# A change to a kernel

A Trainium2 kernel in raw Bass. Each change is traced through the code before it is run; then its result is given, and at the end why.

## The inputs

From the reference program:

~~~python
D_MODEL = 1024
BATCH = 1
SEQ = 512
DEPTH = 1
HEAD_DIM = 64
ROPE_THETA = 10000.0
RMS_EPS = 1e-6
NEG_INF = -1e30
Q_BLOCK = 64
A_HEADS = 8
IDX_HEADS = 8
IDX_DIM = 32
DSA_TOPK_MAX = 256
B_HEADS = 8
B_KV_HEADS = 2
B_GROUP = B_HEADS // B_KV_HEADS
CMP_LEN = 32
CMP_STRIDE = 16
CMP_HIDDEN = 128
SLC_LEN = 64
SLC_TOPN = 16
WINDOW = 512
N_GROUPS = 4
EXPERTS_PER_GROUP = 8
N_EXPERTS = N_GROUPS * EXPERTS_PER_GROUP
TOP_K_INNER = 2
D_EXPERT = 256
MOE_BLOCK = 256
IN_SPLITS = (A_HEADS * HEAD_DIM, HEAD_DIM, HEAD_DIM, IDX_HEADS * IDX_DIM, IDX_DIM, IDX_HEADS,
             B_HEADS * HEAD_DIM, 6 * B_KV_HEADS * HEAD_DIM, 3 * B_HEADS, D_MODEL, D_MODEL)
IN_WIDTH = sum(IN_SPLITS)
SPLIT_POINTS = tuple(int(v) for v in np.cumsum(IN_SPLITS)[:-1])
DEPTH_2 = 2
MIX_WIDTH = D_MODEL
ATT_WIDTH = MIX_WIDTH // 2
FOURIER_WIDTH = MIX_WIDTH - ATT_WIDTH
N_HEADS = 8
HEAD_DIM_2 = ATT_WIDTH // (2 * N_HEADS)
V_HEAD_DIM = 2 * HEAD_DIM_2
N_FGROUPS = 4
Q_BLOCK_2 = 128
def setup_inputs(seed=0):
    out = dict(first_inputs(seed))
    for name, value in second_inputs(seed + 1).items():
        if name != "x":
            out[name + "_2"] = value
    return out
def setup_inputs(seed=0):
    import zlib
    import numpy as np
    out = dict(_drawn_inputs(seed))
    spreads = {}
    factors = {'pe_k': 8.0,
     'b_group': 8.0,
     'b_expert': 8.0,
     'norm_final': 2.699,
     'ln_in_g_2': 5.126,
     'ln_in_b_2': 3.022,
     'subln_g_2': 38.45,
     'b_f_2': 34.529,
     'ln1_g_2': 3.953,
     'ln1_b_2': 3.587,
     'ln2_g_2': 3.871,
     'ln2_b_2': 10.131}
    for name, (base, spread) in spreads.items():
        noise = np.random.default_rng([zlib.crc32(name.encode()), seed]).standard_normal(out[name].shape)
        drawn = base * np.exp(spread * noise) if base else spread * noise
        out[name] = jnp.asarray(drawn.astype(out[name].dtype))
    for name, factor in factors.items():
        out[name] = (out[name] * factor).astype(out[name].dtype)
    return out
~~~

## The kernel

This version passes the check below. Parts that the changes do not touch are left out, as marked.

~~~python
from contextlib import ExitStack
import math
import numpy as np
import concourse.bass as bass
from concourse import mybir
F32 = mybir.dt.float32
F32R = mybir.dt.float32r
I32 = mybir.dt.int32
U32 = mybir.dt.uint32
ALU = mybir.AluOpType
ACT = mybir.ActivationFunctionType
AX = mybir.AxisListType.X
P = 128
# ... lines 14 to 26 left out
RAW = 4
HL = 3
QA, KA, VA, QI, KI, WI, QB, KVB, GB = 0, 512, 576, 640, 896, 928, 936, 1448, 2216
LINE, LINE_AT = 512, 64
class Memory:
# ... lines 32 to 35 left out
        self.pos = 0
    def place(self, dt, *dims):
# ... lines 38 to 53 left out
    def f(self, *dims):
        return self.place(F32, *dims)
    def r(self, *dims):
        return self.place(F32R, *dims)
class Chain:
    def __init__(self, e, sem, n=0):
        self.e, self.sem, self.n = e, sem, n
    def wait(self, back=0):
        if self.n > back:
            self.e.wait_ge(self.sem, self.n - back)
    def inc(self, inst):
        inst.then_inc(self.sem, 1)
# ... lines 66 to 76 stand in the diff
        for c in cols:
            for k in range(0, kt, ks):
                chunks.append((v[:, k:k + ks, c:c + cw], ks, cw))
                if k + 2 * ks <= kt:
                    twins[len(chunks) - 1] = v[:, k:k + 2 * ks, c:c + cw]
    add("proj", io["w_in"], 8, 2, range(0, 2240, 448), 448)
    add("gates", io["w_in"], 8, 4, range(2240, 4288, 256), 256)
    for c in range(0, 1024, 256):
        add("branch", io["w_br_a"], 4, 4, [c], 256)
        add("branch", io["w_br_b"], 4, 4, [c], 256)
    add("wout", io["w_out"], 8, 2, (0, 512), 512)
    for x in range(NEXP + 1):
        if x < NEXP:
            add(f"up{x}", io["w_gate_up"][x], 8, 2, [0], 512, "(p k) n -> p k n")
        if x > 0:
            add(f"down{x - 1}", io["w_down"][x - 1], 2, 1, [0], 1024, "(p k) n -> p k n")
    for l in range(2):
        for n, c in enumerate((0, 512, 1024, 256, 768, 1280, 1536, 1792)):
            add(f"mix{l}", io["w_in_2"][l], 8, 4, [c], 256)
        add(f"dft{l}", io["c_dft"], 4, 2, [0], 512)
        wo = io["w_o_2"][l].rearrange("(k p) n -> p k n", p=P)
        at[f"wo{l}"] = len(chunks)
        for c in (0, 512):
            for k in (4, 6, 0, 2):
                chunks.append((wo[:, k:k + 2, c:c + 512], 2, 512))
        at[f"gu{l}"] = len(chunks)
        for f in range(0, 2816, 256):
            add("_", io["w_gu_2"][l], 8, 4, [f], 256)
# ... lines 105 to 135 stand in the diff
            held[c] = i
            place.append((c, cells[0], 16 * landed[cells[0]]))
            i += 1
    return loads, place, landed
def halves_places(n, apart, whole):
    place, before, last, r = [], [], {}, 0
    for i in range(n):
        if i in whole:
            place.append(None)
            before.append(None)
            continue
        s = HL if i in apart else r % HL
        r += i not in apart
        place.append(s)
        before.append(last.get(s))
        last[s] = i
    return place, before
def build_program(nc, io):
    with ExitStack() as ctx:
        sems = {}
        goes_on = {
# ... lines 157 to 173 left out
            "ff_s": ("tk", 99), "ff_u": ("rq_v", 0), "ff_h": ("cv", 10), "ff_l": ("ve0", 0),
        }
        products = [("pj", 15), ("gt", 8), ("mg", 8), ("wout", 6)]
        for l in range(2):
            products += [(f"fh{l}", 1), (f"k{l}", 1), (f"wo{l}", 6), (f"fg{l}", 1), (f"dn{l}", 1)]
        for i, (name, _) in enumerate(products):
            goes_on["mm_" + name] = ("mm", sum(n for _, n in products[:i]))
        goes_on.update({"mm_gate1": ("mm_gate0", 10), "mm_up1": ("mm_up0", 11), "res_dn0": ("res_wo0", 8), "res_wo1": ("res_wo0", 26),
                        "res_dn1": ("res_wo0", 34)})
        met = {}
        def sem(name):
            name = goes_on.get(name, (name,))[0]
            if name not in sems:
                sems[name] = ctx.enter_context(nc.semaphore("s_" + name))
            return sems[name]
        def at(name, n=0):
            return sem(name), goes_on.get(name, (name, 0))[1] + n
        M = Memory(nc)
        ti = M.place(I32, 96)
        bank = [ctx.enter_context(nc.psum_tensor(f"b{i}", [P, 512], F32)) for i in range(8)]
# ... lines 194 to 209 stand in the diff
        ident = M.f(P)
        zeros = M.f(256)
        mneg = M.f(4)
        eps = M.f(4)
        raw2 = [M.f(2, 1024) for _ in range(2)]
        raw = [x[:, i, :] for x in raw2 for i in range(2)]
        DUP = [M.f(512) for _ in range(2)]
        ring0 = M.pos
        whi = [M.r(1024) for _ in range(HL)]
        wlo = [M.r(1024) for _ in range(HL)]
        FX = M.pos
        PJ = M.f(4, 2240)
# ... lines 222 to 227 left out
        BD = M.f(2, 2, 128)
# ... lines 229 to 242 left out
        M.pos = HT1
# ... lines 244 to 265 left out
        M.pos = KQ
        KS = [M.f(512) for _ in range(3)]
        QS = [M.f(512) for _ in range(2)]
        M.pos = HT1
        QS.append(M.f(512))
        sm = M.f(3, 8)
        M.pos = TM1
# ... lines 273 to 277 left out
        M.pos = OAB
        OA = (M.r(4, 512), M.r(4, 512))
        OB = (M.r(4, 512), M.r(4, 512))
        M.pos = FX
# ... lines 282 to 287 left out
        M.pos = X1E
# ... lines 289 to 292 left out
        M.pos = X1E
        XTO = [(M.r(8, 128), M.r(8, 128)) for _ in range(2)]
        ATO = (M.r(2, 128), M.r(2, 128))
        M.pos = XN0
# ... lines 297 to 301 left out
        M.pos = HT0
# ... lines 303 to 308 left out
        M.pos = HT0 + 3072
# ... lines 310 to 335 left out
        M.pos = OW0
        raw2 += [M.f(2, 1024) for _ in range(3)] + late2[0:3]
        gains = M.f(2, 1024)
        assert M.pos <= M.size
        M.pos = ring0
        raw2 += [M.f(2, 1024) for _ in range(3)] + late2[3:7] + [gains]
        assert M.pos <= FX
        raw += [x[:, i, :] for x in raw2[2:] for i in range(2)]
        M.pos = M.size - 3072
        gF, gL, bL = M.f(1024), M.f(1024), M.f(1024)
        M.pos = X1E
# ... lines 347 to 352 left out
        lamb = M.f(8)
        LPm = M.f(4, 32)
        subg = M.f(4)
# ... lines 356 to 364 stand in the diff
        M.pos = LAY
        CThi, CTlo = M.r(8, 512), M.r(8, 512)
        QT, KT = (CThi[:, 0:4, :], CTlo[:, 0:4, :]), (CThi[:, 4:8, :], CTlo[:, 4:8, :])
# ... lines 368 to 371 left out
        EE0 = M.pos
# ... lines 373 to 378 left out
        UU0 = M.pos
# ... lines 380 to 383 left out
        M.pos = PT0
        c1, wf = M.f(256), M.f(512)
        M.pos = EE0 + 2048
        C1s, wfR = (M.r(256), M.r(256)), (M.r(512), M.r(512))
        M.pos = EE0
        gO, bO = M.f(1024), M.f(1024)
# ... lines 390 to 400 stand in the diff
        SA = M.f(11, 256)
        assert M.pos <= M.size
        M.pos = XS
        whi.append(M.r(1024))
        wlo.append(M.r(1024))
        EV = DUP
        Hs = X1
        def meet(e):
            met[e] = met.get(e, 0) + 4
            e.drain().then_inc(sem("meet"), 1)
            e.wait_ge(sem("meet"), met[e])
        def view(x, i):
            _, a, b = chunks[i]
            return x[:, 0:a * b].rearrange("p (a b) -> p a b", a=a)
        def flat(x, i):
            return x[:, 0:chunks[i][1] * chunks[i][2]]
        def load_chunks(e, first, end):
# ... lines 418 to 431 stand in the diff
                    e.wait_ge(*at("w_lo", halved_by(before)))
                elif RING <= cells[0] < GAINS:
                    e.wait_ge(*at("w_used", CH["up0"]))
                elif GATED <= cells[0] < RING:
                    e.wait_ge(*at("mg_v", 40))
                elif cells[0] >= TAIL:
                    e.wait_ge(*at("w_used", CH["wout"]))
                if len(cells) == 1:
                    e.dma_start(view(raw[cells[0]], i), chunks[i][0]).then_inc(sem(f"w_raw{cells[0]}"), 16)
                else:
# ... lines 442 to 476 stand in the diff
                i = halved["hi"]
# ... lines 478 to 489 stand in the diff
                halved["lo"] += 1
# ... lines 491 to 497 stand in the diff
        def landed_chunk(e, i):
            cell, of, n_landed = RX[i]
            e.wait_ge(*at(f"w_raw{of}", n_landed))
            return view(raw[cell], i)
# ... lines 502 to 505 left out
        def gemm_tail(e, name, units, xhi, xlo, banks, behind):
            w = []
            for t in range(NT):
                sl = slice(t * P, t * P + P)
                for n, (i, ks) in enumerate(units):
                    if t == 0:
                        w.append(chunk(e, i))
                    hi, lo = w[n]
                    for kk, k in enumerate(ks):
                        end = n == len(units) - 1 and kk == len(ks) - 1
                        m = mm3(e, bank[banks[t]][:, :], xhi[:, k, sl], xlo[:, k, sl], hi[:, kk, :], lo[:, kk, :], False, end)
                    if t == 3:
                        m.then_inc(sem("w_used"), 1)
# ... lines 519 to 521 left out
        def gemm_tok(e, name, c0, xhi, xlo, kt, width, banks, free, after=None, tail=0, behind=None, head=0):
            for j in range(len(banks)):
                last = tail if j == len(banks) - 1 else 0
                for s in range(0 if j else head, kt // 2 - last):
# ... lines 526 to 536 left out
                    m.then_inc(sem("w_used"), 1)
# ... lines 538 to 542 left out
        def tok_done(e, name, c0, kt, j, t):
            if t < 3:
                e.wait_ge(*at("mm_" + name, 3 * j + t + 1))
            else:
                e.wait_ge(*at("w_used", c0 + (j + 1) * (kt // 2)))
        def gemm_feat(e, name, c0, xhi, xlo, kt, bs, free, after=None):
            for s in range(kt // 4):
# ... lines 550 to 559 left out
                m.then_inc(sem("w_used"), 1)
                if after:
                    after(e, s)
        def feat_halves(e, name, c0, xhi, xlo, bs, u, amid):
# ... lines 564 to 579 left out
            m.then_inc(sem("w_used"), 2)
# ... lines 581 to 588 left out
        def turn_act(e, u, t, hi, banks):
            for g in range(2):
                pv = bank[banks[2 * (t % 2) + g]][:, :].rearrange("p (k n) -> p k n", k=4)
                e.wait_ge(*at("tr_pe", 8 * u + 2 * t + g + 1))
                e.activation(hi[:, 4 * g:4 * g + 4, t * P:t * P + P], pv, ACT.Copy).then_inc(sem("tr_hi"), 1)
        def turn_dve(e, u, t, hi, lo, banks):
            for g in range(2):
# ... lines 596 to 598 left out
                e.tensor_tensor(l, pv, fr(h), ALU.subtract).then_inc(sem("tr_lo"), 1)
# ... lines 600 to 602 left out
        def gained_act(e, n, t, hi, banks):
# ... lines 604 to 609 left out
            if t == 3:
                e.wait_ge(*at("tr_v", 6 * n + 6))
                e.activation(hi[:, 0:4, t * P:t * P + P], EV[0].rearrange("p (k n) -> p k n", k=4), ACT.Copy).then_inc(sem("tr_hi"), 1)
# ... lines 613 to 624 left out
        def gained_lo(e, n, t, hi, lo):
            for g in ((0, 1) if t < 3 else (1, 0)):
# ... lines 627 to 633 left out
                e.tensor_tensor(l, EV[g].rearrange("p (k n) -> p k n", k=4), fr(h), ALU.subtract).then_inc(sem("tr_lo"), 1)
        def settle(e, n, t, g, b):
# ... lines 636 to 638 left out
            e.tensor_tensor(Hs[:, t, :], Hs[:, t, :], b, ALU.add).then_inc(sem("ln_ov"), 1)
# ... lines 640 to 679 left out
        def ln_offset_dve(e, u, t, b):
            e.wait_ge(*at("ln_ga", 4 * u + t + 1))
            e.tensor_tensor(Hs[:, t, 384:1024], Hs[:, t, 384:1024], b[:, 384:1024], ALU.add).then_inc(sem("ln_ov"), 1)
# ... lines 683 to 710 left out
        def turns(e, n, banks):
# ... lines 712 to 776 left out
        def tensor_norm1(e):
            e.wait_ge(*at("const", 8))
            w = []
            def first_products(t):
                e.wait_ge(*at("tr_lo", 2 * t + 2))
                sl = slice(t * P, t * P + P)
                for s in range(HEAD):
# ... lines 784 to 789 left out
                    if t == 3:
                        m.then_inc(sem("w_used"), 1)
# ... lines 792 to 797 left out
        PJB = [B03, B47, B03, B47, B47]
# ... lines 799 to 802 left out
        def proj_out(e, j, t):
            dst, src = PJ[:, t, 448 * j:448 * j + 448], bank[PJB[j][t]][:, 0:448]
# ... lines 805 to 903 left out
        WA = [AC[:, q, 0:(q + 2) * P] for q in range(3)]
        WB = [TM[:, q, 0:(q + 2) * P] for q in range(3)]
        def vector_topk(e, r):
            src, dst = (WA, WB) if r % 2 == 0 else (WB, WA)
# ... lines 908 to 980 left out
        def scalar_second(e, s):
            e.wait_ge(*at("cp_w2", 2 * s + 2))
            e.wait_ge(*at("sc0", 4))
            for kvh in range(2):
                for h in range(2 if s == 0 else 4):
                    if s == 0:
                        r = slice(64 * h, 64 * h + 64)
                        out, src = kcT[r, kvh, 32 * h:32 * h + 31], bank[2][r, 32 * kvh:32 * kvh + 31]
                    else:
                        out, src = BD[32 * h:32 * h + 31, kvh, h // 2, 64 * (h % 2):64 * (h % 2) + 64], bank[2][0:31, 64 * kvh:64 * kvh + 64]
# ... lines 991 to 1241 left out
        place = {(k, n): p for p, (k, n, _) in enumerate(preps)}
# ... lines 1243 to 1282 left out
        def att_pv(e, k):
            b, qt, w, x = att_tile(k)
            _, kv, pr, first, last, cmp_, _ = branches[b]
# ... lines 1286 to 1528 left out
        def gained(e, j, t):
            h = slice(64 * j, 64 * j + 64)
            view = lambda x: x.rearrange("q (p k) -> q p k", k=8)[:, h, :]
# ... lines 1532 to 1822 left out
        def tensor_experts(e):
# ... lines 1824 to 1833 left out
            def gate_up(c, s):
# ... lines 1835 to 1845 left out
                m.then_inc(sem("w_used"), 1)
            def turn(c):
# ... lines 1848 to 1856 left out
            def down(c):
# ... lines 1858 to 1863 left out
                for f in range(2):
# ... lines 1865 to 1868 left out
                    m.then_inc(sem("w_used"), 1)
# ... lines 1870 to 1885 left out
        def scalar_experts(e):
            def tokens(c):
# ... lines 1888 to 1890 left out
                if c >= 2:
                    e.wait_ge(*at("w_used", CH[f"up{c - 2}"] + 4))
                e.activation(XT[i], pv, ACT.Copy).then_inc(sem("mo_th"), 1)
            tokens(0)
            for c in range(NEXP + 1):
                if c > 0:
                    e.wait_ge(*at("mo_at", c))
                    if c >= 3:
                        e.wait_ge(*at("w_used", CH[f"down{c - 3}"] + 2))
                    e.activation(AT[(c - 1) % 2], bank[6][:, 0:2 * CAP].rearrange("p (k n) -> p k n", k=2), ACT.Copy).then_inc(sem("mo_ah"), 1)
                if c < NEXP:
                    i = c % 2
                    e.wait_ge(*at("w_used", CH[f"up{c}"] + 4))
# ... lines 1904 to 1908 left out
                if c > 0:
                    d, i = c - 1, (c - 1) % 2
                    e.wait_ge(*at("w_used", CH[f"down{d}"] + 2))
                    if d >= 2:
                        e.wait_ge(*at(f"ys{i}", 16 * (d // 2)))
                    for h in range(2):
                        e.activation(YS[i][0:CAP, 512 * h:512 * h + 512], bank[2 + i][CAP * h:CAP * h + CAP, :], ACT.Copy).then_inc(sem("mo_y"), 1)
            e.wait_ge(*at("w_used", CH["mix0"]))
# ... lines 1917 to 2005 left out
        def scalar_over(e, j):
            for g in range(2):
                e.wait_ge(*at("ov_tt", 2 * j + g + 1))
                e.activation(XTO[j % 2][0][:, 4 * g:4 * g + 4, :], bank[4 + g][:, :].rearrange("p (k n) -> p k n", k=4), ACT.Copy).then_inc(sem("ov_th"), 1)
            for s in range(6):
# ... lines 2011 to 2013 left out
                e.activation(OWR[s % 2][0], OW[s % 2], ACT.Copy).then_inc(sem("ov_wh"), 1)
                if s == 3:
# ... lines 2016 to 2018 left out
                    e.activation(ATO[0], bank[6][:, 0:256].rearrange("p (k n) -> p k n", k=2), ACT.Copy).then_inc(sem("ov_ah"), 1)
            c = NEXP + j
            e.wait_ge(*at("ov_mm", 6 * j + 6))
            for n in range(2):
                e.activation(YS[0][:, 512 * n:512 * n + 512], bank[2 + n][:, :], ACT.Copy, scale=TBW[:, c:c + 1]).then_inc(sem("ov_y"), 1)
        def vector_over(e, j):
            for g in range(2):
                h, l = [x[:, 4 * g:4 * g + 4, :] for x in XTO[j % 2]]
                e.wait_ge(*at("ov_th", 2 * j + g + 1))
                e.tensor_tensor(l, bank[4 + g][:, :].rearrange("p (k n) -> p k n", k=4), fr(h), ALU.subtract).then_inc(sem("ov_tl"), 1)
            for s in range(6):
                e.wait_ge(*at("ov_wh", 6 * j + s + 1))
                e.tensor_tensor(OWR[s % 2][1], OW[s % 2], fr(OWR[s % 2][0]), ALU.subtract).then_inc(sem("ov_wl"), 1)
                if s == 3:
# ... lines 2033 to 2035 left out
                    e.tensor_tensor(ATO[1], bank[6][:, 0:256].rearrange("p (k n) -> p k n", k=2), fr(ATO[0]), ALU.subtract).then_inc(sem("ov_al"), 1)
        def gpsimd_over(e, j):
# ... lines 2038 to 2046 left out
                                             bass.IndirectOffsetOnAxis(OIi[:, j, k:k + 1].bitcast(U32), 0)).then_inc(sem(f"ov_w{s % 2}"), 16)
                else:
                    e.indirect_dma_start(OW[s % 2].rearrange("p a b -> p (a b)"), None, wd_rows,
                                         bass.IndirectOffsetOnAxis(OIi[:, j, 4 + s:5 + s].bitcast(U32), 0)).then_inc(sem(f"ov_w{s % 2}"), 16)
# ... lines 2051 to 2057 stand in the diff
            e.dma_start(bL, io["ln_in_b_2"].partition_broadcast(P)).then_inc(sem("gL"), 16)
        def sync_final(e):
            e.wait_ge(*at("over", 1))
            added_up(e)
            for t in range(NT):
                e.dma_start(YA[2 * t + 1], Y2[S + t * P:S + t * P + P, :]).then_inc(sem(f"ya{2 * t + 1}"), 16)
        def tensor_final(e):
            def turn(t):
                e.wait_ge(*at("ln_ap", t + 1))
                turn_pe(e, 2, t, X1[:, t, :], B03)
            for t in range(NT):
                turn(t)
            feat_halves(e, "fh0", CH["mix0"], NHhi, NHlo, (4, 5), 2, no_wait)
# ... lines 2071 to 2162 left out
        def job_done(e, l, j):
            if j in by_used:
                e.wait_ge(*at("w_used", CH[f"mix{l}"] + by_used[j]))
# ... lines 2166 to 2172 left out
        def bank_free(e, l, j, s):
# ... lines 2174 to 2177 left out
            else:
                before = [k for k in order[:order.index(j)] if jbank[k] == 7]
# ... lines 2180 to 2183 left out
        def block_job(e, l, j, halfway):
            kind, n = j[0], int(j[1])
            first = n % 2 == 0
            c0 = CH[f"mix{l}"] + BLK[f"{kind}{n - n % 2}"]
            o = lb(l)[jbank[j]]
            for tt in range(2 if kind == "V" else 1):
                for s in range(2):
# ... lines 2191 to 2201 left out
                    if not first and s == 0 and (kind != "V" or tt == 1):
                        m.then_inc(sem("w_used"), 1)
            return m
        def tensor_job(e, l, j, s=0, halfway=no_wait):
            kind, n = j[0], int(j[1])
# ... lines 2207 to 2236 left out
            if j in by_used:
                m.then_inc(sem("w_used"), 2 if kind == "D" else 1)
            else:
                m.then_inc(sem("jb_mm"), 1)
        def scalar_job(e, l, j):
            kind, n = j[0], int(j[1])
# ... lines 2243 to 2253 left out
            elif kind == "U":
                e.activation(UC[0][:, n, :], o[:, 0:2], ACT.Copy).then_inc(sem("uc_h"), 1)
# ... lines 2256 to 2263 left out
        def vector_job(e, l, j):
            kind, n = j[0], int(j[1])
# ... lines 2266 to 2293 left out
        def sums(p):
# ... lines 2295 to 2360 left out
        def q0_done(e, l, x):
            if x == 0:
                e.wait_ge(*at(f"mm_fh{l}", 1))
            elif x == 1:
                e.wait_ge(*at("w_used", CH[f"mix{l}"] + 2))
# ... lines 2366 to 2369 left out
        def scalar_mixer(e, l):
# ... lines 2371 to 2394 left out
            for s in range(NST + 3):
# ... lines 2396 to 2398 left out
                if 11 <= s < 15:
                    g = s - 11
                    e.wait_ge(*at("fold", 4 * (4 * l + g) + 4))
                    e.activation(UF[0][:, g, :], UU[:, g, :], ACT.Copy).then_inc(sem("uf_h"), 1)
# ... lines 2403 to 2421 left out
        def scalar_turn_p(e, l, k):
            e.wait_ge(*at("m_t", 2 * (NST * l + k) + 1))
            turned_free(e, l, k)
            e.activation(*turned(l, k, 0), ACT.Copy).then_inc(sem("m_h"), 1)
        def scalar_out(e, l, p):
# ... lines 2427 to 2429 left out
            e.activation(OO[p % 2], lb(l)[6][:, :], ACT.Copy).then_inc(sem("m_o"), 1)
# ... lines 2431 to 2433 left out
        def scalar_normed(e, l, p):
            job_left(e, l, f"B{p}")
            e.activation(CThi[:, p, :], OO[p % 2], ACT.Copy).then_inc(sem("n_h"), 1)
        def vector_normed(e, l, p):
            e.wait_ge(*at("n_h", 4 * l + p + 1))
            e.tensor_tensor(CTlo[:, p, :], OO[p % 2], fr(CThi[:, p, :]), ALU.subtract).then_inc(sem("n_l"), 1)
# ... lines 2440 to 2443 left out
        def vector_mixer(e, l):
# ... lines 2445 to 2458 left out
            for x in range(2):
                e.wait_ge(*at("qk0_h", 4 * l + x + 1))
                e.scalar_tensor_tensor(out=QT[1][:, x, :], in0=lb(l)[4 + x][:, :], scalar=qsc[:, x:x + 1], in1=fr(QT[0][:, x, :]),
                                       op0=ALU.mult, op1=ALU.subtract).then_inc(sem("qk0_l"), 1)
# ... lines 2463 to 2465 left out
            e.tensor_tensor(C1s[1], c1, fr(C1s[0]), ALU.subtract).then_inc(sem("spl"), 2)
            e.wait_ge(*at("spl_h", 2 * l + 2))
            e.tensor_tensor(wfR[1], wf, fr(wfR[0]), ALU.subtract).then_inc(sem("spl"), 2)
# ... lines 2469 to 2472 left out
            for x in range(2, 4):
                e.wait_ge(*at("qk0_h", 4 * l + x + 1))
                e.tensor_tensor(KT[1][:, x - 2, :], lb(l)[4 + x][:, :], fr(KT[0][:, x - 2, :]), ALU.subtract).then_inc(sem("qk0_l"), 1)
            for cs in range(2):
                e.wait_ge(*at("w_h", 2 * l + cs + 1))
                e.tensor_tensor(WC[1][:, cs, :], lb(l)[4 + cs][:, :], fr(WC[0][:, cs, :]), ALU.subtract).then_inc(sem("w_l"), 1)
# ... lines 2479 to 2481 left out
            for s in range(NST + 3):
# ... lines 2483 to 2485 left out
                if 11 <= s < 15:
                    e.wait_ge(*at("uf_h", 4 * l + s - 10))
                    e.tensor_tensor(UF[1][:, s - 11, :], UU[:, s - 11, :], fr(UF[0][:, s - 11, :]), ALU.subtract).then_inc(sem("uf_l"), 1)
# ... lines 2489 to 2504 left out
                if s == 13:
                    e.wait_ge(*at("w_lo", halved_by(c0 + 17)))
# ... lines 2507 to 2524 left out
        def gpsimd_mixer(e, l):
            c0 = CH[f"mix{l}"]
            for s in range(NST):
                if 1 <= s <= 12:
                    i = c0 + 5 + s
                    e.wait_ge(*at("w_hi", halved_by(i)))
                    e.wait_ge(*at("w_lo", halved_by(i) - 1))
                    e.wait_ge(*at("m_s", 4 * (NST * l + s) + 1))
                    e.tensor_tensor(flat(wlo[HX[i]], i), flat(raw[RX[i][0]], i), fr(flat(whi[HX[i]], i)), ALU.subtract).then_inc(sem("w_lo"), 1)
                if 9 <= s < 13:
# ... lines 2535 to 2538 left out
                    e.tensor_tensor(UC[1][:, g, :], u[:, 0:2], fr(UC[0][:, g, :]), ALU.subtract).then_inc(sem("uc_l"), 1)
# ... lines 2540 to 2556 left out
        def tensor_wo(e, l):
            c0 = CH[f"wo{l}"]
            def wo_chunk(n):
# ... lines 2560 to 2572 left out
                m.then_inc(sem("w_used"), 1)
# ... lines 2574 to 2602 left out
        def residual(e, name, c0, kt, j, t, banks):
            d = Hs[:, t, 512 * j:512 * j + 512]
            if j == 0:
                e.wait_ge(*at("ln_ov", 4 * int(name[2]) * 2 + 4 * (name[:2] == "dn") + t + 1))
# ... lines 2607 to 2626 left out
        def tensor_ffn(e, l):
            for i in range(11):
                o, c0 = 4 * ((i + l) % 2), CH[f"gu{l}"] + 4 * i
                def free_gate(e, f, i=i):
                    if i >= 2:
                        e.wait_ge(*at("ff_s", 22 * l + 2 * (i - 2) + f + 1))
                def free_up(e, f, i=i):
                    if i >= 2:
                        e.wait_ge(*at("ff_u", 22 * l + 2 * (i - 2) + f + 1))
# ... lines 2636 to 2643 left out
        def tensor_down(e, l):
# ... lines 2645 to 2650 left out
            def turn(t):
                e.wait_ge(*at("ln_ap", 8 + t + 1))
                turn_pe(e, 4, t, Hs[:, t, :], DOWN_TURN)
            for q in range(7):
                if q == 0:
                    e.wait_ge(*at("ff_u", 22 * l + 20))
                elif q in (2, 4):
                    e.wait_ge(*at("ff_u", 22 * l + 22))
                elif q in (3, 5, 6):
                    e.wait_ge(*at(f"res_dn{l}", {3: 4, 5: 10, 6: 2}[q]))
                for c in range(6):
# ... lines 2662 to 2671 left out
                    m.then_inc(sem("w_used"), 1)
# ... lines 2673 to 2679 left out
            for x in range(2):
                for c in (3, 4, 5):
# ... lines 2682 to 2684 left out
                    if x == 1:
                        m.then_inc(sem("w_used"), 1)
                if x == 0:
                    m.then_inc(sem(f"mm_dn{l}"), 1)
            if l == 0:
                e.wait_ge(*at("res_dn0", 12))
                feat_halves(e, "fh1", CH["mix1"], NHhi, NHlo, (0, 1), 4, lambda f: turn({1: 2, 2: 3}[f]) if f else None)
        def scalar_ffn(e, l):
            for i in range(11):
                o, c0 = 4 * ((i + l) % 2), CH[f"gu{l}"] + 4 * i
                hi_to(e, c0 + 1 + HL)
                for f in range(2):
                    n = 22 * l + 2 * i + f
                    if f == 1:
                        e.wait_ge(*at("w_used", c0 + 2))
# ... lines 2700 to 2703 left out
                    if i >= 1:
                        e.wait_ge(*at("ff_u", n - 1))
                    e.activation(SL[f], bank[o + f][:, :], ACT.Silu).then_inc(sem("ff_s"), 1)
                hi_to(e, min(c0 + 3 + HL, len(chunks)))
                for f in range(2):
# ... lines 2709 to 2715 stand in the diff
        def down_block(q):
            return (None, None, SA, FR[:, 0:11, 0:256], FR[:, 11:22, 0:256], FR[:, 0:11, 256:512], FR[:, 11:22, 256:512])[q]
        def scalar_down(e, l):
            c0 = CH[f"dn{l}"]
            for p in range(42):
                q, c = divmod(p, 6)
                hi_to(e, c0 + p + 1)
                if 1 <= q <= 5 and c >= 3:
                    k0, k1 = DOWN_PARTS[c - 3]
                    e.wait_ge(*at("da_s", 44 * l + 44))
                    e.wait_ge(*at("w_used", c0 + 6 * q))
                    e.activation(DA[(q + 1) % 2][0][:, k0:k1, :], down_block(q + 1)[:, k0:k1, :], ACT.Copy).then_inc(sem("da_hi"), 1)
# ... lines 2728 to 2737 left out
                elif l == 0 and (q, c) == (6, 5):
                    hi_to(e, CH["mix1"] + 1)
                    gained_act(e, 2, 1, NHhi, DOWN_TURN)
            ln_apply(e, 2 + 2 * l, 2)
            if l == 0:
                hi_to(e, CH["mix1"] + 2)
                gained_act(e, 2, 2, NHhi, DOWN_TURN)
            ln_apply(e, 2 + 2 * l, 3)
            if l == 0:
                gained_act(e, 2, 3, NHhi, DOWN_TURN)
                hi_to(e, CH["mix1"] + 4)
        def vector_ffn(e, l):
            for i in range(11):
                o, c0 = 4 * ((i + l) % 2), CH[f"gu{l}"] + 4 * i
                lo_to(e, c0 + 3 + HL)
                for f in range(2):
                    n = 22 * l + 2 * i + f
# ... lines 2755 to 2764 stand in the diff
            d, b = Hs[:, t, 512 * j:512 * j + 512], bank[swapped(l, DOWN_BANKS[q])[t % 2]][:, :]
            if before == 0:
                e.wait_ge(*at("ln_ov", 8 * l + 4 + t + 1))
                e.scalar_tensor_tensor(out=d, in0=d, scalar=ALPHA, in1=b, op0=ALU.mult, op1=op).then_inc(sem(f"res_dn{l}"), 1)
            else:
                e.wait_ge(*at(f"res_dn{l}", before))
# ... lines 2771 to 2781 left out
        def down_sums(e, l, q):
            e.wait_ge(*at("w_used", CH[f"dn{l}"] + 6 * q + 6))
# ... lines 2784 to 2809 left out
        def down_last(e, l, t):
            if t == 2:
                e.wait_ge(*at(f"mm_dn{l}", 1))
            else:
                e.wait_ge(*at("w_used", CH[f"dn{l}"] + 42))
            down_sum(e, l, 6, t, 0, 15 + t, 13 + t, ALU.add)
            down_stats(e, l, t, 0, 15 + t, 5 + 2 * t)
        def vector_down(e, l):
            c0, u = CH[f"dn{l}"], 2 + 2 * l
            for p in range(42):
                q, c = divmod(p, 6)
                lo_to(e, c0 + p + 1)
                if 1 <= q <= 5 and c >= 3:
# ... lines 2823 to 2825 left out
                    e.tensor_tensor(al[:, k0:k1, :], down_block(q + 1)[:, k0:k1, :], fr(ah[:, k0:k1, :]), ALU.subtract).then_inc(sem("da_lo"), 1)
# ... lines 2827 to 2860 left out
        def gpsimd_ffn(e, l):
            for k in range(22):
                j = k % 11
                if k >= 11:
                    c = Chain(e, *at("da_s", 44 * l + 4 * j))
                    a11, a21, a12, a22 = FR[:, j, 0:256], FR[:, j, 256:512], FR[:, k, 0:256], FR[:, k, 256:512]
                    e.wait_ge(*at("ff_u", 22 * l + k + 1))
                    c.inc(e.tensor_tensor(SA[:, j, :], a21, a22, ALU.subtract))
                    c.wait()
                    c.inc(e.tensor_tensor(a21, a11, a21, ALU.subtract))
                    c.wait()
                    c.inc(e.tensor_tensor(a11, SA[:, j, :], a11, ALU.subtract))
                e.wait_ge(*at("ff_h", 22 * l + k + 1))
                if k == 11:
                    e.wait_ge(*at("ln_ov", 8 * l + 8))
                ah, al = DA[k < 11]
                e.tensor_tensor(al[:, j, :], FR[:, k, 0:256], fr(ah[:, j, :]), ALU.subtract).then_inc(sem("ff_l"), 1)
                if k >= 11:
                    e.wait_ge(*at("ff_l", 22 * l + k + 1))
                    c.wait()
                    c.inc(e.tensor_tensor(a12, a12, a11, ALU.add))
# ... lines 2882 to 2897 stand in the diff
                if l == 0:
                    gained_pool(e, 2, t, NHhi)
                else:
                    ln_offset_pool(e, 4, t, bD)
# ... lines 2902 to 2908 left out
        def sync_out(e):
            ov = io["out"].rearrange("(t p) n -> p t n", p=P)
            for t in range(NT):
                e.wait_ge(*at("ln_og", t + 1))
                e.wait_ge(*at("ln_ov", 16 + t + 1))
# ... lines 2914 to 2968 left out
        def sync_program(e):
            sync_norm1(e)
            load_chunks(e, 0, CH["mix0"])
# ... lines 2972 to 2978 stand in the diff
        tensor_program(nc.tensor)
        scalar_program(nc.scalar)
        vector_program(nc.vector)
_INS = ["x", "c_pos", "c_invf", "norm_mix", "w_in", "pe_k", "w1_k", "w2_k", "pe_v", "w1_v", "w2_v", "w_br_a", "w_br_b", "w_out",
        "norm_ffn", "w_group", "b_group", "w_expert", "b_expert", "w_gate_up", "w_down", "norm_final", "ln_in_g_2", "ln_in_b_2",
        "w_in_2", "lam_params_2", "subln_g_2", "w_f_2", "b_f_2", "w_o_2", "ln1_g_2", "ln1_b_2", "w_gu_2", "w_down_2", "ln2_g_2",
# ... lines 2985 to 3018 left out
    io = {n: nc.dram_tensor("in_" + n, a.shape, mybir.dt.from_np(a.dtype), kind="ExternalInput").ap() for n, a in arrays.items()}
# ... lines 3020 to 3023 left out
~~~

## The check

Each version is built for the chip and then run in the instruction-level simulator with its race detector on. The run must end, and the outputs must be finite and agree with the reference within bounds. A version can fail by a data race, a semaphore race, a deadlock, NaN or inf, wrong values, a read of memory that it has not written, or a refusal by the build. The simulator fills memory that was never written with NaN and refuses most reads of bytes that still belong to an earlier tile. The race detector takes semaphore waits and drains, with what follows from them, as order. Queue order serves between TensorE's matmuls and transposes, except in the row-tile case below; on another engine it does not order a compute instruction's write after an earlier compute instruction's read, whatever the distance. It also counts as data races, when nothing orders them, two engines on one PSUM bank and 32-partition quadrant, reads included; two matmuls from different row tiles of one tiling mode into one bank and quadrant; and two Pool instructions in which different Q7 cores both read or both write the same 16 partitions, the cores being counted from each operand's start partition. A wait on an engine's compute instruction covers its earlier compute instructions. Most reads of SBUF or PSUM bytes last written under another tensor's name are refused, padding included.

## Change 1, to the kernel above

~~~diff
--- before.py
+++ after.py
@@ -66,11 +66,10 @@
         self.n += 1
 def fr(ap):
     return ap.bitcast(F32)
-DN_FIRST = ((1, 0), (0, 0), (0, 1), (1, 1), (1, 1), (0, 1), (1, 0))
-DN_KIND = ("raw", "held", "sum", "sum", "raw", "pair", "sum")
-DN_SECOND = {2: (0, 1), 3: (1, 1), 5: (1, 1), 6: (1, 0)}
+DN_FROM = ((1, 0), (0, 0), 0, 1, (1, 1), 2, 3)
+DN_QUADS = ((0, 0), (0, 1), (1, 1), (1, 0))
 def weight_chunks(io):
-    chunks, at, twins, kinds, added = [], {}, {}, {}, {}
+    chunks, at, twins = [], {}, {}
     def add(name, w, kt, ks, cols, cw, rows="(k p) n -> p k n"):
         at.setdefault(name, len(chunks))
         v = w.rearrange(rows, p=P)
@@ -105,31 +104,23 @@
             add("_", io["w_gu_2"][l], 8, 4, [2816 + f], 256)
         wd = io["w_down_2"][l].rearrange("(k p) n -> p k n", p=P)
         at[f"dn{l}"] = len(chunks)
-        for q, (kq, fq) in enumerate(DN_FIRST):
+        for src in DN_FROM:
             for c in range(6):
-                k, n = 11 * kq + 2 * c, min(2, 11 - 2 * c)
-                kinds[len(chunks)] = DN_KIND[q]
-                if q in DN_SECOND:
-                    k2, f2 = DN_SECOND[q]
-                    added[len(chunks)] = wd[:, 11 * k2 + 2 * c:11 * k2 + 2 * c + n, 512 * f2:512 * f2 + 512]
-                chunks.append((wd[:, k:k + n, 512 * fq:512 * fq + 512], n, 512))
-    return chunks, at, twins, kinds, added
+                n = min(2, 11 - 2 * c)
+                if isinstance(src, int):
+                    chunks.append((io["sums"][l][src][:, 2 * c:2 * c + n, :], n, 512))
+                else:
+                    k, f = 11 * src[0] + 2 * c, 512 * src[1]
+                    chunks.append((wd[:, k:k + n, f:f + 512], n, 512))
+    return chunks, at, twins
 SINGLES = [(0,), (1,), (2,), (3,)]
 TAIL, GATED, RING, MERGED, GAINS = 4, 10, 16, 22, 30
 PAIRS = [(4, 5), (6, 7), (8, 9), (30, 31), (10, 11), (12, 13), (14, 15), (0, 1), (2, 3), (16, 17), (18, 19), (20, 21), (22, 23), (24, 25), (26, 27), (28, 29)]
-def raw_places(n, first, end, kinds):
+def raw_places(n, first, end):
     loads, place, held, landed = [], [], {}, {}
-    i = passed = 0
+    i = 0
     while i < n:
-        kind = kinds.get(i, "raw")
-        if kind in ("held", "sum"):
-            if kind == "held":
-                loads.append((i, None, None))
-            place.append(None)
-            i += 1
-            passed += 1
-            continue
-        cells = PAIRS[(i - first) // 2 % len(PAIRS)] if first <= i < end else SINGLES[(i - passed) % RAW]
+        cells = PAIRS[(i - first) // 2 % len(PAIRS)] if first <= i < end else SINGLES[i % RAW]
         loads.append((i, cells, max((held[c] for c in cells if c in held), default=None)))
         landed[cells[0]] = landed.get(cells[0], 0) + 1
         for c in cells:
@@ -194,16 +185,17 @@
         H2 = nc.dram_tensor("s_h2", [S, D], F32).ap()
         GT = nc.dram_tensor("s_gt", [16, P, S], F32).ap()
         Y2 = nc.dram_tensor("s_y2", [2 * S, D], F32).ap()
-        chunks, CH, twins, KIND, ADDED = weight_chunks(io)
+        WS = [[nc.dram_tensor(f"s_ws{l}{n}", [P, 11, 512], F32).ap() for n in range(4)] for l in range(2)]
+        chunks, CH, twins = weight_chunks({**io, "sums": WS})
         WHOLE = range(CH["up0"], CH["mix0"])
-        LOADS, RX, landed = raw_places(len(chunks), CH["up0"], CH["mix0"], KIND)
+        LOADS, RX, landed = raw_places(len(chunks), CH["up0"], CH["mix0"])
         HX, HB = halves_places(len(chunks), (CH["gu0"], CH["mix1"], CH["gu1"]), WHOLE)
         ATT = {"at_s": 96, "at_m": 96, "at_x": 96, "at_r": 48, "at_t": 96, "at_h": 48, "at_l": 48, "at_p": 96}
         for cell, a, m in ((20, "at_s", "m_s"), (22, "at_m", "m_m"), (24, "at_x", "m_x"), (26, "at_r", "m_r"), (18, "at_t", "m_t"), (16, "at_h", "m_h"), (28, "at_l", "m_l"), (30, "at_p", "tr_v")):
             goes_on[f"w_raw{cell}"] = (a, ATT[a])
             goes_on[m] = (a, ATT[a] + 16 * landed[cell])
-        for c, cell in enumerate((4, 6, 8, 10, 12, 14)):
-            goes_on[f"w_held{c}"] = (f"w_raw{cell}", 16 * landed[cell])
+        for name, cell in (("ws_in0", 4), ("ws_in1", 6), ("ws_in2", 8), ("ws_in3", 10), ("ws_add", 12), ("ws_out", 14)):
+            goes_on[name] = (f"w_raw{cell}", 16 * landed[cell])
         def halved_by(i):
             assert i not in WHOLE
             return i + 1 if i < CH["up0"] else i + 1 - len(WHOLE)
@@ -356,9 +348,6 @@
         bfc = M.f(8)
         NHhi, NHlo = M.r(8, 512), M.r(8, 512)
         LAY = M.pos
-        M.pos = LAY - 8192
-        WH = [M.f(8, 512) for _ in range(2)]
-        assert M.pos == LAY
         st3 = small[:, 0:16]
         YA = [M.f(1024) for _ in range(8)]
         scr3 = M.f(1024)
@@ -390,11 +379,17 @@
         M.pos = LAY
         FR = M.f(22, 512)
         DA = [None, (M.r(11, 256), M.r(11, 256))]
+        DA0 = M.pos
         DA[0] = (M.r(11, 256), M.r(11, 256))
         XS = M.pos
         SL = [M.f(512) for _ in range(2)]
-        M.pos = XS
-        WT = M.f(6, 256)
+        WA4 = []
+        for pos, end in ((DA0, EE0), (EE0 + 2048, XS), (EE0 + 3072, XS), (XS + 1024, UU0)):
+            M.pos = pos
+            WA4.append(M.f(2, 512))
+            assert M.pos <= end
+        M.pos = EE0
+        WA1 = [M.f(1, 512) for _ in range(4)]
         M.pos = UU0
         gD, bD = M.f(1024), M.f(1024)
         M.pos = UU0
@@ -418,14 +413,6 @@
             for i, cells, before in LOADS:
                 if not first <= i < end:
                     continue
-                if cells is None:
-                    l, c = (0 if i < CH["dn1"] else 1), down_at(i)[1]
-                    e.wait_ge(*at("w_used", CH[f"dn{l}"]))
-                    if c >= 4:
-                        e.wait_ge(*at("ff_u", 22 * l + 22))
-                    for kk in range(chunks[i][1]):
-                        e.dma_start(held_rows(c, kk), halves_of(chunks[i][0], kk)).then_inc(sem(f"w_held{c}"), 16)
-                    continue
                 if before in WHOLE:
                     e.wait_ge(*at("w_used", before + 1))
                 elif before is not None:
@@ -442,35 +429,53 @@
                     _, a, b = chunks[i]
                     d = raw2[cells[0] // 2].rearrange("p a b -> p (a b)").rearrange("p (a b) -> p a b", a=2 * a)
                     e.dma_start(d, twins[i]).then_inc(sem(f"w_raw{cells[0]}"), 16)
-        def down_at(i):
-            return divmod(i - CH["dn0"] if i < CH["mix1"] else i - CH["dn1"], 6)
-        def held_chunk(c):
-            if c < 4:
-                return WH[c // 2][:, 4 * (c % 2):4 * (c % 2) + 4, 256:512]
-            return WT[:, 4 * (c - 4):min(4 * (c - 4) + 4, 6), :]
-        def held_rows(c, kk):
-            return held_chunk(c)[:, 2 * kk:2 * kk + 2, :]
-        def halves_of(w, kk):
-            return w[:, kk, :].rearrange("p (h n) -> p h n", h=2)
-        def held_in(i):
-            l, (q, c) = (0 if i < CH["dn1"] else 1), down_at(i)
-            n = chunks[i][1]
-            if q == 1:
-                return at(f"w_held{c}", 16 * n * (l + 1))
-            return at(f"w_sum{c}", 16 * ((3 * n + 1) * l + (n if q == 2 else 2 * n if q == 3 else 3 * n + 1)))
-        def source(i):
-            if RX[i] is None:
-                return held_chunk(down_at(i)[1])
-            return flat(raw[RX[i][0]], i)
-        def split(x, i):
-            x = flat(x, i)
-            return x.rearrange("p (r n) -> p r n", n=256) if RX[i] is None else x
-        def source_in(e, i):
-            if RX[i] is None or i in ADDED:
-                e.wait_ge(*held_in(i))
+        def sum_rows(g):
+            return WA1 if g == 5 else WA4
+        def sums_before(l, g, n=0):
+            return 24 * l + 4 * g + n
+        def load_quads(e, l, g):
+            wd = io["w_down_2"][l].rearrange("(k p) n -> p k n", p=P)
+            n = min(2, 11 - 2 * g)
+            if g == 0:
+                e.wait_ge(*at("w_used", CH[f"gu{l}"] + 1))
+                e.wait_ge(*at("ff_s", 22 * l + 1))
+            elif g == 5:
+                e.wait_ge(*at("ln_ov", 8 * l + 8))
             else:
-                cell, of, n_landed = RX[i]
-                e.wait_ge(*at(f"w_raw{of}", n_landed))
+                e.wait_ge(*at("ws_out", 16 * sums_before(l, g)))
+            for x, (kq, fq) in enumerate(DN_QUADS):
+                k, f = 11 * kq + 2 * g, 512 * fq
+                e.dma_start(sum_rows(g)[x], wd[:, k:k + n, f:f + 512]).then_inc(sem(f"ws_in{x}"), 16)
+        def store_sums(e, l, g):
+            n = min(2, 11 - 2 * g)
+            for turn, x in enumerate((0, 1, 2, 3)):
+                e.wait_ge(*at("ws_add", sums_before(l, g, turn + 1)))
+                e.dma_start(WS[l][(0, 2, 1, 3)[x]][:, 2 * g:2 * g + n, :], sum_rows(g)[x]).then_inc(sem("ws_out"), 16)
+        def add_quads(e, l, g, turns):
+            for turn in turns:
+                out, other = ((0, 1), (1, 2), (2, 0), (3, 2))[turn]
+                for x in (out, other):
+                    e.wait_ge(*at(f"ws_in{x}", 16 * (6 * l + (6 if g >= 4 else g + 1))))
+                if turn:
+                    e.wait_ge(*at("ws_add", sums_before(l, g, turn)))
+                a, b = sum_rows(g)[out], sum_rows(g)[other]
+                e.tensor_tensor(a, a, b, ALU.add).then_inc(sem("ws_add"), 1)
+        def load_layer(e, l, first):
+            gu, dn = CH[f"gu{l}"], CH[f"dn{l}"]
+            for g in range(5):
+                i = gu + 4 * g + 8
+                load_chunks(e, first, i)
+                load_quads(e, l, g)
+                if g == 4:
+                    load_quads(e, l, 5)
+                load_chunks(e, i, i + 2)
+                store_sums(e, l, g)
+                if g == 4:
+                    store_sums(e, l, 5)
+                first = i + 2
+            load_chunks(e, first, dn + 12)
+            e.wait_ge(*at("ws_out", 16 * 24 * (l + 1)))
+            load_chunks(e, dn + 12, dn + 42)
         halved = {"hi": 0, "lo": 0}
         def hi_to(e, n):
             while halved["hi"] < n:
@@ -478,12 +483,11 @@
                 halved["hi"] += 1
                 if i in WHOLE:
                     continue
-                source_in(e, i)
+                cell, of, n_landed = RX[i]
+                e.wait_ge(*at(f"w_raw{of}", n_landed))
                 if HB[i] is not None:
                     e.wait_ge(*at("w_used", HB[i] + 1))
-                if i == CH["mix1"]:
-                    e.wait_ge(*at("w_lo", halved_by(i - 1)))
-                e.activation(split(whi[HX[i]], i), source(i), ACT.Copy).then_inc(sem("w_hi"), 1)
+                e.activation(flat(whi[HX[i]], i), flat(raw[cell], i), ACT.Copy).then_inc(sem("w_hi"), 1)
         def lo_to(e, n):
             while halved["lo"] < n:
                 i = halved["lo"]
@@ -491,7 +495,7 @@
                 if i in WHOLE:
                     continue
                 e.wait_ge(*at("w_hi", halved_by(i)))
-                e.tensor_tensor(split(wlo[HX[i]], i), source(i), fr(split(whi[HX[i]], i)), ALU.subtract).then_inc(sem("w_lo"), 1)
+                e.tensor_tensor(flat(wlo[HX[i]], i), flat(raw[RX[i][0]], i), fr(flat(whi[HX[i]], i)), ALU.subtract).then_inc(sem("w_lo"), 1)
         def chunk(e, i):
             e.wait_ge(*at("w_lo", halved_by(i)))
             return view(whi[HX[i]], i), view(wlo[HX[i]], i)
@@ -2051,7 +2055,7 @@
             e.wait_ge(*at("ov_y", 2 * j + 2))
             e.indirect_dma_start(Y2, table(1, P, c), YS[0][:, :], None, bounds_check=2 * S - 1, oob_is_err=False).then_inc(sem("ov_out"), 16)
         def sync_gains(e):
-            last = max(i for i, cells, _ in LOADS if cells and cells[0] in (TAIL + 4, GAINS))
+            last = max(i for i, cells, _ in LOADS if cells[0] in (TAIL + 4, GAINS))
             e.wait_ge(*at("w_used", last + 2))
             e.dma_start(gF, io["norm_final"].partition_broadcast(P)).then_inc(sem("gF"), 16)
             e.dma_start(gL, io["ln_in_g_2"].partition_broadcast(P)).then_inc(sem("gL"), 16)
@@ -2709,7 +2713,7 @@
                     k = 2 * i + f
                     e.wait_ge(*at("ff_u", 22 * l + k + 1))
                     if k == 11:
-                        e.wait_ge(*at("ln_ov", 8 * l + 8))
+                        e.wait_ge(*at("ws_out", 16 * 24 * (l + 1)))
                     e.activation(DA[k < 11][0][:, k % 11, :], FR[:, k, 0:256], ACT.Copy).then_inc(sem("ff_h"), 1)
             scalar_down(e, l)
             meet(e)
@@ -2755,10 +2759,16 @@
                     e.wait_ge(*(at(f"mm_up{l}", i + 1) if f == 0 else at("w_used", c0 + 4)))
                     e.wait_ge(*at("ff_s", n + 1))
                     e.tensor_tensor(FR[:, 2 * i + f, :], bank[o + 2 + f][:, :], SL[f], ALU.mult).then_inc(sem("ff_u"), 1)
+                    if f == 0 and i < 5:
+                        add_quads(e, l, i, (0, 1))
                 if i < 4:
                     if i == 0:
                         e.wait_ge(*at("gO", 32 * (l + 1)))
                     settle(e, 1 + 2 * l, i, gO, bO)
+                if i < 5:
+                    add_quads(e, l, i, (2, 3))
+                if i == 4:
+                    add_quads(e, l, 5, (0, 1, 2, 3))
             vector_down(e, l)
             meet(e)
         def down_sum(e, l, q, t, j, n, before, op):
@@ -2882,16 +2892,7 @@
             gpsimd_down(e, l)
             meet(e)
         def gpsimd_down(e, l):
-            c0, u = CH[f"dn{l}"], 2 + 2 * l
-            for q, before in ((2, 1), (3, 2), (6, 3)):
-                for c in range(6):
-                    e.wait_ge(*at("w_lo", halved_by(c0 + 6 * before + c)))
-                    for kk in range(chunks[c0 + 6 * q + c][1]):
-                        e.dma_start(held_rows(c, kk), halves_of(ADDED[c0 + 6 * q + c], kk), accum_op=ALU.add).then_inc(sem(f"w_sum{c}"), 16)
-            for c in range(6):
-                cell, of, n_landed = RX[c0 + 30 + c]
-                e.wait_ge(*at(f"w_raw{of}", n_landed))
-                e.dma_start(view(raw[cell], c0 + 30 + c), ADDED[c0 + 30 + c], accum_op=ALU.add).then_inc(sem(f"w_sum{c}"), 16)
+            u = 2 + 2 * l
             ln_root(e, u, 0)
             ln_root(e, u, 1)
             for t in (0, 1):
@@ -2972,7 +2973,8 @@
             sync_gains(e)
             load_chunks(e, CH["mix0"], CH["mix0"] + RAW)
             sync_final(e)
-            load_chunks(e, CH["mix0"] + RAW, len(chunks))
+            load_layer(e, 0, CH["mix0"] + RAW)
+            load_layer(e, 1, CH["mix1"])
             sync_out(e)
         sync_program(nc.sync)
         gpsimd_program(nc.gpsimd)
~~~

### Trace

1. The diff, in order.
 - `DN_FROM`/`DN_QUADS` replace the first/kind/second tables, and `weight_chunks` takes chunks for q = 2, 3, 5, 6 from `io["sums"]`.
 - `raw_places` loses the kinds. Every chunk outside the expert range takes cell `i % 4`.
 - DRAM tensors `WS[l][n]` ([P, 11, 512]) appear, and `ws_in0..3`, `ws_add`, `ws_out` continue `w_raw4..14`.
 - `WH` and `WT` go; `WA4` (four of 2x512) and `WA1` (four of 1x512) come.
 - `load_chunks` loses the held branch. New: `load_quads`, `store_sums`, `add_quads`, `load_layer`.
 - `hi_to`/`lo_to` use raw cells only, and the mix1 wait goes.
 - `sync_gains` loses a test on `cells`.
 - The scalar wait at k == 11 changes from `ln_ov` to `ws_out`.
 - Vector gains the adds, Pool loses the accumulating DMAs, and sync calls `load_layer`.

2. Are the sums the right matrices? Quadrants: Q0=(0,0), Q1=(0,1), Q2=(1,1), Q3=(1,0). Turns `((0,1),(1,2),(2,0),(3,2))` give:
 - a0 = Q0+Q1
 - a1 = Q1+Q2
 - a2 = Q2+(Q0+Q1)
 - a3 = Q3+a2

 `(0, 2, 1, 3)[x]` stores them as WS0=a0, WS2=a1, WS1=a2, WS3=a3. Before, q2 was held (0,0) plus (0,1); q3 added (1,1); q5 was (0,1)+(1,1); q6 added (1,0). `DN_FROM` names 0, 1, 2, 3 for q = 2, 3, 5, 6, so all four match. Turn 2 reading the already summed a0 is what q3 needs.

3. Do the shapes agree? For g < 5, n = 2, WA4 is 2x512 and the WS slice is `2g:2g+2`. For g = 5, n = 1, WA1 is 1x512 and the slice is `10:11`. Rows 0..10 of WS are all written. Vector adds F32 SBUF to SBUF, in place, both inputs over all partitions, so legal.

4. Are the adds ordered among themselves? Turn 1 writes a1, which turn 0 read; turn 2 writes a2, which turn 1 read. `if turn: e.wait_ge(*at("ws_add", sums_before(l, g, turn)))` covers both. Store x waits for turn x, and no later turn writes an x already stored: turn 2 only reads a0 and turn 3 only reads a2. Closed.

5. Reuse of WA4 between groups. `load_quads(g)` for g = 1..4 waits `ws_out` at 16*(24l+4g), the full count of every store issued so far. The Trainium skill says only the full multiple of 16 shows that the data has moved, and this is the full one. The last store waited for the fourth add, so all adds of g-1 are done too. At g = 4 both g = 4 and g = 5 loads are in flight on the same `ws_in`; the wait `6 if g >= 4` asks for both, so neither can stand in for the other. Increments for the next group are issued after the waits for this one have passed, so the values are not ambiguous.

6. Semaphore bases. `ws_add` sits on `w_raw12` at `16 * landed[12]`, vector adding 1 each: 24 per layer, g = 5 ending at 24l+24. `ws_in` gets 6 per layer each and `ws_out` 24. Cells 4 to 14 are not among the cells lent to `ATT`, and their expert landings are finished before the layers. Consistent.

7. Where do WA4 and WA1 lie? LAY+11264 ends FR, DA0 = LAY+16896, XS = LAY+22528.
 - WA4[0] is DA0..DA0+1024; WA4[1] and [2] are EE0+2048..EE0+4096; the asserts bound these by EE0 and XS.
 - WA4[3] is XS+1024..XS+2048, bounded by UU0; it is exactly `wlo[3]`.
 - WA1 is EE0..EE0+2048, which is gO and bO.

 EE0 and UU0 are computed on omitted lines, so the asserts are not evaluable.

8. Does WA4[3] meet a live `wlo[3]`? It holds chunk gu{l}, and `load_quads(0)` waits `w_used` at gu+1, so PE has read it. The next writer is the mix1 residue in `lo_to`, which follows `w_hi`, hence scalar, which earlier waited for `ws_out` at 16*24(l+1). SL ends at XS+1024 and is not touched. The removed mix1 wait guarded WT under `whi[3]`; WT is gone, and SL's readers are covered by scalar's own `ff_u` wait. Closed.

9. WA1 over gO and bO: `load_quads(5)` waits `ln_ov` at 8l+8, the fourth `settle`. That add of bO must follow the multiplication by gO; its wait lines are omitted, but the offset is meaningless before the gain.

10. DA[0] covers WA4[0..2] and WA1. Scalar's first DA[0] write is at k = 11, now after all 24 stores, the last of them after the adds and the g = 5 load, so the old `ln_ov` order is implied. Pool's DA[0] write waits `ff_h` for the same k, which follows scalar. Before the phase, `ff_s` 22l+1 and `w_used` put the quad load after the first gate products, which need the whole of NH and so the earlier vector and Pool work.

11. Can sync starve the ring? Before `store_sums(g)` sync has issued chunks below gu+4g+10. The last, gu+4g+9, needs `w_lo` of gu+4g+5, and vector's `lo_to(c0 + 3 + HL)` at i = g reaches gu+4g+5 before its adds. At i = g+1 vector and scalar want chunks below gu+4g+10, all issued. With g = 0: chunks below gu+8, quads, below gu+10, store. With g = 4: below gu+24, both quads, below gu+26, stores; vector at i = 4 needs below gu+22. No cycle appears.

12. g = 4 more closely. Vector's `add_quads(4, (0, 1))` needs the g = 5 load, which needs settle 3, done at i = 3. Scalar at i = 5 (k = 11) waits for stores that need vector's i = 4 only; its i = 4 inputs are already produced. Closed.

13. WS reads start at chunk dn+12 (q = 2), and `load_layer` waits `ws_out` at 16*24(l+1) immediately before `load_chunks(e, dn + 12, dn + 42)`. Chunks up to dn+11 are raw. Layer 0 ends at dn0+42 = mix1, where layer 1 begins; coverage has no gap. Each layer has its own WS.

14. Ring cells: `i % 4` with `before` taken from `held`, so each reload waits for the right `w_lo`. Removing the Pool DMAs leaves raw cells written by sync alone. The visible uses of the removed names are all gone.

15. Forecast: no fault follows from the printed lines. The riskiest access is the quad load into `wlo[3]` and the gO/bO rows, closed by the `w_used` gu+1 and `ln_ov` 8l+8 waits. What remains open is the value of EE0 and UU0 behind the asserts. A pass is expected.

Verdict before the run: it passes the check (chance of passing: 79 in 100).

### Result

The version passed the check. It also gave the right result on a Trainium2 chip.

## Why change 1 passed

A near version failed with a semaphore race:

~~~text
SemaphoreRace: DVE (I-21310) waits for semaphore $109 s_w_raw4 >= 176, which can be met by SP (I-737) (incremented it to 176) and also by SP (I-742) (incremented it to 192): on hardware the wait may pass after either.
~~~

From that version to this one:

~~~diff
--- before.py
+++ after.py
@@ -456,5 +456,5 @@
                 out, other = ((0, 1), (1, 2), (2, 0), (3, 2))[turn]
                 for x in (out, other):
-                    e.wait_ge(*at(f"ws_in{x}", 16 * (6 * l + g + 1)))
+                    e.wait_ge(*at(f"ws_in{x}", 16 * (6 * l + (6 if g >= 4 else g + 1))))
                 if turn:
                     e.wait_ge(*at("ws_add", sums_before(l, g, turn)))
~~~

The riskiest spot is g = 4. `load_layer` issues `load_quads(e, l, 4)` and `load_quads(e, l, 5)` back to back, so two loads on each `ws_in` semaphore can be in flight when the adds of g = 4 wait: the second load waits only for `ln_ov`, not for those adds. `add_quads` therefore asks for `16 * (6 * l + (6 if g >= 4 else g + 1))`, the total of both.

For g = 0 to 3 the plain count is safe. The next group's load waits `ws_out` at `16 * sums_before(l, g)`; those stores follow the adds, which follow the waits.

The near version asked for `16 * (6 * l + g + 1)`. Its message names `s_w_raw4`, which carries `ws_in0`. The threshold 176 equals base + 80 for l = 0, g = 4, so the base is 96; l = 1 would leave base 0, although cell 4 has landings. I-737 is then likely g = 4's first quadrant load and I-742 g = 5's, which raises the count to 192, the value that the present line requires.

The deciding rule comes from the message, and the Trainium skill's DMA page supports it: with two DMAs on one semaphore, early engine completions of the second can fill the first's count. The near version was not run on a chip. This version also gave the right result there.

The trace in hindsight. Step 5 decided it: it saw "both g = 4 and g = 5 loads are in flight on the same `ws_in`" and closed that with the 6, exactly the near version's failing line.

Step 14 is false in "each reload waits for the right `w_lo`": when `before in WHOLE`, the code waits `w_used` at `before + 1` instead.

Steps 6 (expert landings finished), 9 (settle's order) and 10 (earlier vector and Pool work) rested partly on left-out lines; step 7 left the EE0 and UU0 asserts open. The pass settles those asserts for the build and shows no race in the simulator; the chip run gave right values.

To carry over. When a change issues two DMA loads on one semaphore before the first is waited for, check that the wait asks for the full count of both, or that something orders the second load after that wait or after the first load's increments.
